# A change to a kernel

A Trainium2 kernel in raw Bass. Each change is traced through the code before it is run; then its result is given, and at the end why.

## The inputs

From the reference program:

~~~python
D_MODEL = 1024
BATCH = 1
SEQ = 1024
DEPTH = 2
N_MIXERS = 2
N_LAYERS_A = (DEPTH + 1) // 2
N_LAYERS_B = DEPTH // 2
CHUNK = 64
EPS = 1e-6
GDN_HEADS = 8
GDN_DK = 128
GDN_DV = 128
GDN_CONV = 4
GDN_QK = GDN_HEADS * GDN_DK
GDN_V = GDN_HEADS * GDN_DV
GDN_QKV = 2 * GDN_QK + GDN_V
GDN_IN = 2 * GDN_QK + 2 * GDN_V + 2 * GDN_HEADS
GLA_HEADS = 4
GLA_DK = D_MODEL // 2 // GLA_HEADS
GLA_DV = D_MODEL // GLA_HEADS
GLA_GATE_RANK = 16
GLA_TAU = 16.0
GLA_K = GLA_HEADS * GLA_DK
GLA_V = GLA_HEADS * GLA_DV
GLA_IN = 2 * GLA_K + 2 * GLA_V + GLA_GATE_RANK
D_FF = 2816
FFN_CONV = 3
kernel_name = "hybrid_gdn_gla_convglu_sandwich"
_drawn_inputs = setup_inputs
def setup_inputs(seed: int = 0) -> dict:
    key = jax.random.key(seed)
    ks = jax.random.split(key, 20)
    f32 = jnp.float32
    nrm = lambda k, shape, scale: jax.random.normal(k, shape, f32) * scale
    gain = lambda k, shape: 1.0 + 0.05 * jax.random.normal(k, shape, f32)
    dt = jnp.exp(jax.random.uniform(ks[4], (N_LAYERS_A, GDN_HEADS), f32,
                                    np.log(1e-3), np.log(1e-1)))
    return {
        "x": jax.random.normal(ks[0], (BATCH, SEQ, D_MODEL), f32),
        "gdn_w_in": nrm(ks[1], (N_LAYERS_A, D_MODEL, GDN_IN), D_MODEL ** -0.5),
        "gdn_conv_w": nrm(ks[2], (N_LAYERS_A, GDN_CONV, GDN_QKV), GDN_CONV ** -0.5),
        "gdn_a_log": jnp.log(jax.random.uniform(ks[3], (N_LAYERS_A, GDN_HEADS), f32, 1.0, 16.0)),
        "gdn_dt_bias": dt + jnp.log(-jnp.expm1(-dt)),
        "gdn_o_norm": gain(ks[5], (N_LAYERS_A, GDN_DV)),
        "gdn_w_out": nrm(ks[6], (N_LAYERS_A, GDN_V, D_MODEL), GDN_V ** -0.5),
        "gla_w_in": nrm(ks[7], (N_LAYERS_B, D_MODEL, GLA_IN), D_MODEL ** -0.5),
        "gla_w_gate_up": nrm(ks[8], (N_LAYERS_B, GLA_GATE_RANK, GLA_K), GLA_GATE_RANK ** -0.5),
        "gla_gate_bias": nrm(ks[9], (N_LAYERS_B, GLA_K), 0.1),
        "gla_o_norm": gain(ks[10], (N_LAYERS_B, GLA_DV)),
        "gla_w_out": nrm(ks[11], (N_LAYERS_B, GLA_V, D_MODEL), GLA_V ** -0.5),
        "mix_pre_norm": gain(ks[12], (DEPTH, D_MODEL)),
        "mix_post_norm": gain(ks[13], (DEPTH, D_MODEL)),
        "ffn_pre_norm": gain(ks[14], (DEPTH, D_MODEL)),
        "ffn_post_norm": gain(ks[15], (DEPTH, D_MODEL)),
        "ffn_w_up": nrm(ks[16], (DEPTH, D_MODEL, 2 * D_FF), D_MODEL ** -0.5),
        "ffn_conv_w": nrm(ks[17], (DEPTH, FFN_CONV, 2 * D_FF), FFN_CONV ** -0.5),
        "ffn_w_down": nrm(ks[18], (DEPTH, D_FF, D_MODEL), D_FF ** -0.5),
    }
def setup_inputs(seed=0):
    import zlib
    import numpy as np
    out = dict(_drawn_inputs(seed))
    spreads = {}
    factors = {}
    for name, (base, spread) in spreads.items():
        noise = np.random.default_rng([zlib.crc32(name.encode()), seed]).standard_normal(out[name].shape)
        drawn = base * np.exp(spread * noise) if base else spread * noise
        out[name] = __import__('jax').numpy.asarray(drawn.astype(out[name].dtype))
    for name, factor in factors.items():
        out[name] = (out[name] * factor).astype(out[name].dtype)
    return out
~~~

## The kernel

This version passes the check below. Parts that the changes do not touch are left out, as marked.

~~~python
import math
from contextlib import ExitStack
import concourse.bass as bass
from concourse import mybir
P = 128
T = 1024
D = 1024
KT = D // P
NT = T // P
HALF = 512
EPS = 1e-6
F32 = mybir.dt.float32
# ... lines 13 to 27 left out
def buffers(nc, ctx, home=None):
# ... lines 29 to 33 left out
    def ps(name, shape, dt=F32):
        return ctx.enter_context(nc.psum_tensor(name, shape, dt))
# ... lines 36 to 38 left out
def semaphores(nc, ctx, tag):
# ... lines 40 to 43 left out
    def clear():
        engines = (nc.sync, nc.gpsimd, nc.scalar, nc.vector)
        numbers = sorted(s.num for s in made)
# ... lines 47 to 52 left out
        for n, run in enumerate(runs):
            engines[n % len(engines)].sem_clear(run)
# ... lines 55 to 245 left out
        at, n = place(k)
# ... lines 247 to 1405 left out
def gdn(nc, consts, w_in, w_gates, conv_w, a_log, dt_bias, o_gain, x_hi, x_lo, x_raw, mixed, cum_rows, w_out, x_in, x_out,
        post_gain, pre_gain, follows, lead, w_down, w_sums, s_sums):
    ident, upper, ones, eps = consts["ident"], consts["upper"], consts["ones"], consts["eps"]
    ctx = ExitStack()
    with ctx:
# ... lines 1411 to 1441 left out
        on = chunks("on")
# ... lines 1443 to 1479 left out
        def by_chunk(x, at=0):
# ... lines 1481 to 1516 left out
        s_first_added, s_second_added, s_fourth_added = s_sums
# ... lines 1518 to 1629 left out
        def _(pool):
# ... lines 1631 to 1645 left out
                pool.memset(u[i][:, 0:pad], 0.0)
            pool.memset(near_cT[:, :, :], 0.0)
            pool.memset(lane_x[:, :], 0.0)
            pool.drain()
            pool.memset(lane_x[:, 0:B * B:B + 1], 1.0)
            pool.drain().then_inc(s_set, 1)
            def split(h, k):
                pool.wait_ge(s_hi, begun(h, k))
                s = slot(k)
                pool.tensor_tensor(w_lo[s][:, :], raw[s][:, :], w_hi[s][:, :].bitcast(F32), ALU.subtract) \
                    .then_inc(s_lo, 1)
            def coupling(h, n):
                if n == 0:
                    out, a, mask = (x.rearrange("p c (b half t) -> p c b half t", half=2, t=B)[:, :, :, 1, :]
                                    for x in (near_cT[:, :, :], aT[:, :, :], each(masks[:, JOINS[0], :])))
                    pool.tensor_tensor(out, a, mask, ALU.mult).then_inc(s_ct, 1)
                    return
                if n > 1:
                    pool.wait_ge(s_m1p, 2 * J * h + 2 * n)
                elif not peeled(h):
                    pool.wait_ge(s_m1p, 2 * J * h)
                pool.tensor_tensor(cT[:, :, :], aT[:, :, :], each(masks[:, JOINS[n], :]), ALU.mult) \
                    .then_inc(s_ct, 1)
            def near_blocks(h):
                pool.drain()
                pool.wait_ge(s_at, h + 1)
                for q in range(4):
                    at = slice(2 * B * q, 2 * B * (q + 1))
                    if q:
                        pool.drain()
                    ins = pool.tensor_tensor(near[at, :, :], aT[at, :, at], each(ones[at, 0:2 * B]), ALU.mult)
                ins.then_inc(s_near, 1)
                pool.drain()
            def spread(h, i):
                pool.wait_ge(s_back, 2 * h + i + 1)
                pool.tensor_tensor((first, firstT)[i][:, :, :].rearrange("p c (q x) -> p c q x", q=4),
                                   back[i][:, 0, :, :].unsqueeze(2).to_broadcast([P, NT, 4, 2 * B]),
                                   in_quarter[:, :].unsqueeze(1).unsqueeze(3).to_broadcast([P, NT, 4, 2 * B]),
                                   ALU.mult).then_inc(s_first, 1)
            split(0, 0)
            def body(h):
                split(h, 1)
                near_blocks(h)
                coupling(h, 0)
                if not peeled(h):
                    add_second_sum(h - 1)
                if peeled(h):
                    split(h, 2)
                spread(h, 0)
                if not peeled(h):
                    split(h, 2)
                spread(h, 1)
                coupling(h, 1)
                if not final(h):
                    split(h, 3)
                coupling(h, 2)
                if not peeled(h):
                    pool.wait_ge(s_kdp, 8 * h)
                pool.wait_ge(s_fac, h + 1)
                pool.tensor_tensor(kn[:, :, :], kt[:, :, :], wide(factor_end[:, :]), ALU.mult).then_inc(s_kn, 1)
                pool.wait_ge(s_kc, h + 1)
                if final(h):
                    PoolTail.weight(pool, 0)
                pool.tensor_tensor(kb[:, :, :], kt[:, :, :], wide(hg[:, G_CUM_EXP, :]), ALU.mult).then_inc(s_kb, 1)
                if not final(h):
                    split(h, 4)
                if not peeled(h):
                    add_fourth_sum(h - 1)
                add_first_sums(h)
            def after(h):
                for kt_ in range(1, 5):
                    PoolTail.weight(pool, kt_)
                PoolTail.mixed_tile(pool, 0)
                PoolTail.weight(pool, 5)
                PoolTail.weight(pool, 6)
                PoolTail.mixed_tile(pool, 1)
                PoolTail.weight(pool, 7)
                add_second_sum(L)
                for t in range(2, NT):
                    PoolTail.mixed_tile(pool, t)
# ... lines 1726 to 1731 stand in the diff
            def high(h, k):
                s = slot(k)
                act.wait_ge(s_raw[s], 16 * (2 * h + (k + 1) // 2) + 16)
                if not (peeled(h) and k < 1):
                    act.wait_ge(s_a, halves(h, k - SLOTS, 1))
                act.activation(w_hi[s][:, :], raw[s][:, :], ACT.Copy).then_inc(s_hi, 1)
            def evict(h, k, half):
                cols = slice(half * HALF, (half + 1) * HALF)
                if k == 0 and not peeled(h):
                    act.wait_ge(s_g, h)
                act.wait_ge(s_a, halves(h, k, half))
                if k == 3 or (final(h) and k == 2):
                    if half == 0 and not peeled(h):
                        act.wait_ge(s_ost, 16 * h)
                    act.activation(zc[:, cols], pa[:, cols], ACT.Silu).then_inc(s_u, 1)
                    return
                out = u[1] if k in (0, 2) else u[0]
                ins = act.activation(out[:, pad + half * HALF:pad + (half + 1) * HALF], pa[:, cols], ACT.Copy)
                if k in (0, 1):
                    row = taps[:, bass.ds(3 * h + 2 * k, 1), :]
                    ins = act.activation((qT, vT)[k][:, cols], pa[:, cols], ACT.Copy, scale=row[:, 0, pad:pad + 1])
                ins.then_inc(s_u, 1)
            def silu(x, count):
                act.wait_ge(s_conv, count)
                act.activation(x[:, :], x[:, :], ACT.Silu).then_inc(s_silu, 1)
            def decay_exps(h):
                act.wait_ge(s_dm, h + 1)
                act.activation(decay[:, :, :], decay[:, :, :], ACT.Exp).then_inc(s_dx, 1)
                act.wait_ge(s_col, 16 * h + 16)
                if not peeled(h):
                    act.wait_ge(s_qd, h)
                act.activation(from_start[:, :, :], by_chunk(columns), ACT.Exp).then_inc(s_dx, 1)
            def key_squares(h):
                act.wait_ge(s_ktok, h + 1)
                if not peeled(h):
                    act.wait_ge(s_ct, J * h)
                act.activation(aT[:, :, :], by_chunk(pm), ACT.Square).then_inc(s_ksq, 1)
                if not peeled(h):
                    act.wait_ge(s_kb, h)
                act.activation(kt[:, :, :], by_chunk(pm), ACT.Copy).then_inc(s_kc, 1)
            def key_deviation(h):
                act.wait_ge(s_kss, h + 1)
                act.activation(stdk[:, :], ssk[:, :], ACT.Sqrt, bias=eps[:, 0:1]).then_inc(s_kstd, 1)
            def tail_beside():
                return {0: lambda: ScalarTail.weight(act, 5),
                        1: lambda: (ScalarTail.weight(act, 6), ScalarTail.mixed_tile(act, 1)),
                        2: lambda: (ScalarTail.weight(act, 7), ScalarTail.mixed_tile(act, 2)),
                        3: lambda: ScalarTail.keep(act, 0, 0),
                        4: lambda: ScalarTail.mixed_tile(act, 3),
                        5: lambda: ScalarTail.keep(act, 0, 1),
                        6: lambda: ScalarTail.mixed_tile(act, 4),
                        7: lambda: ScalarTail.keep(act, 1, 0)}
            def scan(h, projects, scans):
                beside = {} if projects else tail_beside()
                if projects:
                    beside = {0: lambda: high(h, 1),
                              1: lambda: evict(h, 0, 0),
                              3: lambda: (evict(h, 0, 1), high(h, 2)),
                              5: lambda: evict(h, 1, 0)}
                for n in range(NT):
                    if scans:
                        act.wait_ge(s_vnp, 8 * (h - 1) + n + 1)
                        act.activation(vn[n % 2][:, :], pt[:, T:T + P], ACT.Copy).then_inc(s_vn, 1)
                    if n == 0 and projects and not peeled(h):
                        evict(h - 1, 3, 1)
                    if n in beside:
                        beside[n]()
            def output_copy(h):
                act.wait_ge(s_kdp, 8 * h + 8)
                act.activation(on[:, :, :], by_chunk(pt), ACT.Copy).then_inc(s_oc, 1)
                act.drain()
            def output_squares(h):
                act.activation(inv[:, :, :], on[:, :, :], ACT.Square).then_inc(s_sqo, 1)
            def output_deviation(h):
                act.wait_ge(s_sso, h + 1)
                act.activation(stdo[:, :], sso[:, :], ACT.Sqrt, scale=1.0 / P, bias=eps[:, 0:1]) \
                    .then_inc(s_stdo, 1)
            def output_norm(h):
                act.wait_ge(s_rso, h + 1)
                for c in range(NT):
# ... lines 1812 to 2431 left out
        on = sb("l_on", [P, NT, GLA_DV])
# ... lines 2433 to 2933 left out
def build_program(nc, x, gdn_w_in, gdn_w_gates, gdn_conv_w, gdn_a_log, gdn_dt_bias, gdn_o_gain, gdn_w_out,
# ... lines 2935 to 2939 left out
    with ExitStack() as ctx:
# ... lines 2941 to 2953 left out
        s_sums = [ctx.enter_context(nc.semaphore(f"{n}_sums_made")) for n in ("first_and_third", "second", "fourth")]
# ... lines 2955 to 2966 left out
        with lead_stack:
            gdn(nc, consts, gdn_w_in, gdn_w_gates, gdn_conv_w, gdn_a_log, gdn_dt_bias, gdn_o_gain, x_hi, x_lo, x_raw,
                mixed, cum_rows, gdn_w_out, x, x_mid[0], mix_post[0:1, :], ffn_pre[0:1, :], ahead, lead, ffn_w_down,
                w_sums, s_sums)
# ... lines 2971 to 3035 left out
~~~

## The check

Each version is built for the chip and then run in the instruction-level simulator with its race detector on. The run must end, and the outputs must be finite and agree with the reference within bounds. A version can fail by a data race, a semaphore race, a deadlock, NaN or inf, wrong values, a read of memory that it has not written, or a refusal by the build. The simulator fills memory that was never written with NaN and refuses most reads of bytes that still belong to an earlier tile. The race detector takes semaphore waits and drains, with what follows from them, as order. Queue order serves between TensorE's matmuls and transposes, except in the row-tile case below; on another engine it does not order a compute instruction's write after an earlier compute instruction's read, whatever the distance. It also counts as data races, when nothing orders them, two engines on one PSUM bank and 32-partition quadrant, reads included; two matmuls from different row tiles of one tiling mode into one bank and quadrant; and two Pool instructions in which different Q7 cores both read or both write the same 16 partitions, the cores being counted from each operand's start partition. A wait on an engine's compute instruction covers its earlier compute instructions. Most reads of SBUF or PSUM bytes last written under another tensor's name are refused, padding included.

## Change 1, to the kernel above

~~~diff
--- before.py
+++ after.py
@@ -1726,6 +1726,8 @@
                 follows.low(pool)
                 add_fourth_sum(L)
                 pool.wait_ge(s_fourth_added, 16 * H)
+                for s in s_sums:
+                    pool.sem_clear(range(s.num, s.num + 1))
             heads(pool, body, after)
         @block.scalar
         def _(act):
~~~

### Trace

1. The diff has one hunk, at the end of the Pool block's `after(h)`. After `pool.wait_ge(s_fourth_added, 16 * H)` it adds a loop of three `pool.sem_clear(range(s.num, s.num + 1))`, one per member of `s_sums`. It touches `s_first_added`, `s_second_added` and `s_fourth_added`. No buffer, PSUM bank, shape or index changes.

2. Legality. `clear()` already holds `engines = (nc.sync, nc.gpsimd, nc.scalar, nc.vector)` and `engines[n % len(engines)].sem_clear(run)`, so the Pool engine has the instruction. `s.num` is used there as well: `sorted(s.num for s in made)`. Each new range covers one semaphore number. How `runs` is formed sits in lines 47 to 52, which are left out. Nothing printed makes the operand illegal, and no space is added.

3. Ownership. `s_sums` is made in `build_program`: `nc.semaphore(f"{n}_sums_made")` for `first_and_third`, `second`, `fourth`. It is created in the outer `ExitStack`, so it outlives `gdn`, and it is unpacked as `s_first_added, s_second_added, s_fourth_added = s_sums`. The printed code has no earlier clear of these three.

4. Who increments? The helpers `add_first_sums`, `add_second_sum` and `add_fourth_sum` are called from the Pool block. Their bodies are left out. The printed wait, `16 * H`, is a multiple of 16. The Trainium skill, "DMA: Bandwidth & Descriptors", states that a DMA raises its semaphore by 16, posted by the DMA engines after their data lands. With eight heads, `16 * H` is 128: one DMA completion per fourth sum. The increments therefore come asynchronously from DMA engines, not from the Pool datapath.

5. Loop for `s_fourth_added`. `body(0)` is peeled and skips it. `body(1)` calls `add_fourth_sum(0)`, giving 16. `body(4)` calls `add_fourth_sum(3)`, giving 64. `body(7)` calls `add_fourth_sum(6)`, giving 112. `after` calls `add_fourth_sum(L)`, giving 128. The count agrees with `16 * H`. Can an increment land after the clear? `pool.wait_ge(s_fourth_added, 16 * H)` passes only at 128, the total, so every increment precedes the clear. On the increment side this semaphore is closed by that line.

6. Loop for `s_second_added`. `body(1)` calls `add_second_sum(0)`, `body(4)` calls `add_second_sum(3)`, `body(7)` calls `add_second_sum(6)`, and `after` calls `add_second_sum(L)` following `PoolTail.weight(pool, 7)`. That is eight calls. Is the last call's completion ordered before the new clear? Between that call and the clear stand `PoolTail.mixed_tile(pool, t)` for t = 2 to 7, `follows.low(pool)`, `add_fourth_sum(L)` and the wait on `s_fourth_added`. No printed line waits on `s_second_added`.

7. Loop for `s_first_added`. `add_first_sums(h)` closes every body, h = 0 to 7. The last call ends `body(7)`, just before `after`. No printed Pool line waits on `s_first_added` afterwards either.

8. Does the wait on the fourth semaphore cover the other two through queue order? The same skill page warns that DMAs on one engine and queue are not ordered, and that the ordering a kernel author has is the completion semaphore. It does describe the semaphore write as strongly ordered per DMA engine, and the check counts only waits, drains and what follows from them. No printed line shows whether reaching 128 on `s_fourth_added` establishes the last increments of the first and second semaphores.

9. One route could still close steps 6 and 7: a wait on those semaphores inside `add_fourth_sum`, `add_second_sum`, `PoolTail` or `follows.low`. Those lines are left out. On the printed lines, no order is seen between the clears of `s_first_added` and `s_second_added` and their final increments.

10. Waits by other engines. Any other engine waiting on these semaphores must have passed its wait before the clear. Such waits are not printed, nor are the uses of `s_sums` after `gdn` returns, lines 2971 to 3035. A later `wait_ge` on a cleared count would never be met and would hang. That hang would come after the clear has executed, so later than the unordered clear itself.

11. Neighbours on Pool. The instruction before is the wait and the one after is the end of `after`. The clears read and write no SBUF, so no Q7 core conflict and no data race arises from them. No waits are removed.

12. Weighing. The clear of `s_fourth_added` is covered by the preceding wait. The clears of `s_first_added`, which runs first, and of `s_second_added` have no printed wait for their totals, and their increments come from DMA completions. That missing order holds on every schedule and is met at the clear. A deadlock from a later consumer is possible, but it comes afterwards and rests on unseen lines. The forecast is a semaphore race at the clear of a sum semaphore that Pool never waited on.

Verdict before the run: it fails with a semaphore race (chance of passing: 27 in 100).

### Result

The version failed with a semaphore race.

~~~text
SemaphoreRace: Pool (I-4169) drains, which waits for semaphore $100  to reach 256, the software DGE's count for the DMAs it queued on it, but the semaphore is at 0 after being decremented or cleared by Pool (I-836) without a dma_reset: on hardware Pool is still waiting (dma_reset the semaphore before clearing it).
~~~

## Trying a fix

The message blames a missing reset, not the late increment that steps 6, 7 and 12 of the trace feared. Pool (I-836) took semaphore $100 to 0 without a `dma_reset`. The software DGE still holds 256 as its count for the DMAs queued on it, so Pool's later drain (I-4169) waits for a value that is gone. Eight calls of `add_first_sums` with two DMAs of 16 each give 256, which matches `first_and_third`, so $100 is likely `s_first_added`. The added `pool.sem_clear(range(s.num, s.num + 1))` set it off. The repair that the message names is to reset the DGE's count before each clear. `s_second_added` and `s_fourth_added` likely count Pool DMAs too, so the reset belongs inside the loop, for every member of `s_sums`. The clears stay.

~~~diff
--- before.py
+++ after.py
@@ -1728,4 +1728,5 @@
                 pool.wait_ge(s_fourth_added, 16 * H)
                 for s in s_sums:
+                    pool.dma_reset(range(s.num, s.num + 1))
                     pool.sem_clear(range(s.num, s.num + 1))
             heads(pool, body, after)
~~~

With the reset before each clear, the software DGE no longer expects 256 on $100, and the later drain has nothing to wait for. The same holds for the other two semaphores. The operand form of `dma_reset` is inferred from `sem_clear`, so a build refusal is possible. A wait on a cleared sum by another engine, or a last increment not ordered before the clear, could still show. The first run got past I-836 without either complaint, which favours a pass. Chance of passing: 70 in 100.

The patched version passed the check.

The run confirms that a `dma_reset` before each clear removes the reported fault; the patched version was not run on a chip. It cures the fault and keeps all three clears. "two DMAs of 16 each" guesses at a left-out body. Only $100 was reported, so no run tested the resets of the other two semaphores alone. The patch adds no `wait_ge`. No other printed place needs mending.

## Why change 1 failed

The rule comes from the message: Pool's software DGE keeps its own count for the DMAs it queued on a semaphore, and a later Pool drain waits for that count. A clear alone leaves it standing.

In the original kernel no printed line clears `s_sums`, so the semaphore presumably still held its total at any later drain. What protects the `sem_clear` in `clear()` is not printed.

The trace in hindsight. The forecast named the right kind of failure by a wrong cause. Step 12 decided it, blaming absent waits on `s_first_added` and `s_second_added`. The message reports no unordered increment, and the patched version adds no `wait_ge`, so that was not the fault reported.

Step 12 is false in "That missing order holds on every schedule and is met at the clear": the failure is met at a later Pool drain, and the patched version passes with no added `wait_ge`, so the check found no missing order at its clears. Its "covered by the preceding wait" misses the reported rule, which likely binds `s_fourth_added` too (not run alone). Step 11 looks no further than the end of `after`, and so misses that drain.

Steps 4 to 7 and 9 rested on left-out helper bodies. Step 4's DMA increments hold for $100 by the message. Step 10's hang is absent in the simulator: the patched version clears all three semaphores and ends.

To carry over. When a change adds `sem_clear`, or a decrement, on a semaphore that Pool-issued DMAs increment, check for a `dma_reset` on the same range before it. By the simulator's message, a later Pool drain otherwise waits for the software DGE's old count; the message names `dma_reset` alone as the remedy.
